# Spatial-gating mixer in layer B: v kept as one fp32 tensor and the token-mixing matmuls run in plain fp32 instead of split high and low float32r parts

A Trainium2 kernel in raw Bass, reviewed for correctness before it was run.

## The reference

~~~python
import jax, jax.numpy as jnp
from jax import lax
import numpy as np
D_MODEL = 1024
BATCH = 1
SEQ = 512
DEPTH = 2
EXPAND = 2
E_WIDTH = EXPAND * D_MODEL
CONV_W = 3
CHUNK = 128
SG_HEADS = 8
SG_HEAD_DIM = E_WIDTH // SG_HEADS
N_MIXERS = 2
N_A = (DEPTH + 1) // 2
N_B = DEPTH // 2
EPS = 1e-6
kernel_name = "hybrid_shortconv_gmlp_adaln_encoder"
def _rmsnorm(x, g):
    xf = x.astype(jnp.float32)
    y = xf * lax.rsqrt(jnp.mean(xf * xf, axis=-1, keepdims=True) + EPS)
    return (y * g.astype(jnp.float32)).astype(x.dtype)
def _layernorm(x, g, b):
    xf = x.astype(jnp.float32)
    mu = jnp.mean(xf, axis=-1, keepdims=True)
    var = jnp.mean(jnp.square(xf - mu), axis=-1, keepdims=True)
    y = (xf - mu) * lax.rsqrt(var + EPS)
    return (y * g.astype(jnp.float32) + b.astype(jnp.float32)).astype(x.dtype)
def _modulation(c, w_mod, b_mod):
    m = jax.nn.silu(c) @ w_mod + b_mod
    shift, scale, gate = jnp.split(m, 3, axis=-1)
    return shift[:, None, :], scale[:, None, :], gate[:, None, :]
def _short_conv_mixer(h, w_in, w_conv, w_out):
    proj = h @ w_in
    z, bg, cg, xh = jnp.split(proj, 4, axis=-1)
    y = cg * xh
    yp = jnp.pad(y, ((0, 0), (1, 1), (0, 0)))
    y = (yp[:, :-2] * w_conv[:, 0] + yp[:, 1:-1] * w_conv[:, 1]
         + yp[:, 2:] * w_conv[:, 2])
    y = bg * y * jax.nn.silu(z)
    return y @ w_out
def _spatial_gating_mixer(h, w_in, ln_g, ln_b, w_s, b_s, w_out):
    bsz, s, _ = h.shape
    proj = h @ w_in
    z = proj[..., :E_WIDTH]
    uv = jax.nn.gelu(proj[..., E_WIDTH:], approximate=False)
    u, v = jnp.split(uv, 2, axis=-1)
    v = _layernorm(v, ln_g, ln_b)
    vc = v.reshape(bsz, s // CHUNK, CHUNK, SG_HEADS, SG_HEAD_DIM)
    sv = jnp.einsum('gpq,bnqge->bnpge', w_s, vc) + b_s.T[None, None, :, :, None]
    sv = sv.reshape(bsz, s, E_WIDTH)
    y = u * sv * jax.nn.silu(z)
    return y @ w_out
def setup_inputs(seed: int = 0) -> dict:
    key = jax.random.key(seed)
    ks = jax.random.split(key, 16)
    f32 = jnp.float32
    D, E = D_MODEL, E_WIDTH
    x = jax.random.normal(ks[0], (BATCH, SEQ, D), f32)
    c = jax.random.normal(ks[1], (BATCH, D), f32)
    norm_g = 1.0 + 0.05 * jax.random.normal(ks[2], (DEPTH, D), f32)
    w_mod = 0.2 * D ** -0.5 * jax.random.normal(ks[3], (DEPTH, D, 3 * D), f32)
    b_mod = 0.02 * jax.random.normal(ks[4], (DEPTH, 3 * D), f32)
    a_w_in = D ** -0.5 * jax.random.normal(ks[5], (N_A, D, 4 * E), f32)
    a_w_conv = CONV_W ** -0.5 * jax.random.normal(ks[6], (N_A, E, CONV_W), f32)
    a_w_out = E ** -0.5 * jax.random.normal(ks[7], (N_A, E, D), f32)
    b_w_in = D ** -0.5 * jax.random.normal(ks[8], (N_B, D, 3 * E), f32)
    b_ln_g = 1.0 + 0.05 * jax.random.normal(ks[9], (N_B, E), f32)
    b_ln_b = 0.02 * jax.random.normal(ks[10], (N_B, E), f32)
    b_w_s = CHUNK ** -0.5 * jax.random.normal(ks[11], (N_B, SG_HEADS, CHUNK, CHUNK), f32)
    b_b_s = 1.0 + 0.1 * jax.random.normal(ks[12], (N_B, SG_HEADS, CHUNK), f32)
    b_w_out = E ** -0.5 * jax.random.normal(ks[13], (N_B, E, D), f32)
    final_g = 1.0 + 0.05 * jax.random.normal(ks[14], (D,), f32)
    return {"x": x, "c": c, "norm_g": norm_g, "w_mod": w_mod, "b_mod": b_mod,
            "a_w_in": a_w_in, "a_w_conv": a_w_conv, "a_w_out": a_w_out,
            "b_w_in": b_w_in, "b_ln_g": b_ln_g, "b_ln_b": b_ln_b,
            "b_w_s": b_w_s, "b_b_s": b_b_s, "b_w_out": b_w_out,
            "final_g": final_g}
def reference(x, c, norm_g, w_mod, b_mod, a_w_in, a_w_conv, a_w_out,
              b_w_in, b_ln_g, b_ln_b, b_w_s, b_b_s, b_w_out, final_g):
    for i in range(DEPTH):
        shift, scale, gate = _modulation(c, w_mod[i], b_mod[i])
        h = _rmsnorm(x, norm_g[i]) * (1.0 + scale) + shift
        j = i // N_MIXERS
        if i % N_MIXERS == 0:
            y = _short_conv_mixer(h, a_w_in[j], a_w_conv[j], a_w_out[j])
        else:
            y = _spatial_gating_mixer(h, b_w_in[j], b_ln_g[j], b_ln_b[j],
                                      b_w_s[j], b_b_s[j], b_w_out[j])
        x = x + gate * y
    return _rmsnorm(x, final_g)
_drawn_inputs = setup_inputs
def setup_inputs(seed=0):
    import zlib
    import numpy as np
    out = dict(_drawn_inputs(seed))
    spreads = {}
    factors = {'norm_g': 5.288, 'b_mod': 3.064, 'b_ln_g': 45.952, 'b_ln_b': 189.746, 'b_b_s': 23.921}
    for name, (base, spread) in spreads.items():
        noise = np.random.default_rng([zlib.crc32(name.encode()), seed]).standard_normal(out[name].shape)
        drawn = base * np.exp(spread * noise) if base else spread * noise
        out[name] = __import__('jax').numpy.asarray(drawn.astype(out[name].dtype))
    for name, factor in factors.items():
        out[name] = (out[name] * factor).astype(out[name].dtype)
    return out
~~~

## The kernel before

This version passed the check below.

Parts that the change does not touch are left out, as marked.

~~~python
from contextlib import ExitStack
import numpy as np
import concourse.bass as bass
from concourse import mybir
F32 = mybir.dt.float32
F32R = mybir.dt.float32r
ACT = mybir.ActivationFunctionType
ALU = mybir.AluOpType
P = 128
D = 1024
S = 512
E = 2048
KD = D // P
KE = E // P
NCH = S // P
HALF = S // 2
EPS = 1e-6
SLOT = 1024
RING = 4
N_RSQRT = 6
X_STEPS = KD + 2 + 1
SQUARES = KD + 2
SQ_STEPS = 1 + 6 + 2
SQ_START = 7
FREE = 2
WARM = (6, 2)
WARM_END = 8
LEAD = 0
AHEAD = 3
OFF = 6
PAIRS = KE // 2
DPAIRS = KD // 2
W_AOUT = 8
W_BV = W_AOUT + 4 * DPAIRS
W_BUZ = W_BV + 16
W_BOUT = W_BUZ + 4 * PAIRS
W_END = W_BOUT + 4 * DPAIRS
Q_MINUS_W = -5
BY_DMA = (3, 5, 4, 6, 7)
START_ORDER = (["s0"] * 4 + [0] + ["s1"] * 4 + [2, 1] + ["s2"] * 4 + [3] + ["s3"] * 4
               + [5, 4, 6, 7, "m0", "m1", "m2", "m3"])
S_AT = [[q for q, what in enumerate(START_ORDER) if what == f"s{kp}"] for kp in range(4)]
CUT_ORDER = [what for what in START_ORDER if not isinstance(what, str)]
Q_START = len(START_ORDER)
Q_RING = Q_START - 4
W_ROUNDS = len(CUT_ORDER) // RING
S_RING = 12
S_DIRECT = (2, 1, 0, 0)
WIDE = 120
WIDE_AT = 32
A_ORDER = ["m0", "m1", "m2", "m3", 0, 1, 2, 3, 4, 5, 6, 7]
Q_LATE = Q_START + len(A_ORDER) * (PAIRS - 1)
ORDER = ("Q1 Q5 Q6 Q2 Q7 Q4", "Q1 Q3 Q6 Q5 Q2 Q7 Q4", "Q1 Q3 Q6 Q5 Q2 Q7 Q4", "Q1 Q3 Q6 Q5 Q7 Q2 Q4 Q3")
PER_STEP = 28
NTH = {}
# ... lines 56 to 60 left out
N_W = 3584
LOOP_MODS = {1: 10, 2: 12, 3: 14, 4: 16, 5: 18, 6: 8, 7: 9}
AOUT_MODS = [[(13, 0), (13, 1)], [(15, 0), (15, 1), (17, 0), (17, 1)], [(19, 0), (19, 1), (11, 0), (11, 1)], []]
BOUT_MODS = [[(20, 0), (20, 1)], [(21, 0), (21, 1), (22, 0), (22, 1)], [(23, 0), (23, 1)]]
ACC_AT = {10: 0, 12: 1, 14: 2, 16: 3, 18: 4, 8: 5, 9: 6, 13: 7, 15: 8, 17: 9, 19: 0, 11: 1, 20: 0, 21: 1, 22: 2, 23: 3}
COLUMNS = [[[8, 9, 10, 12], [14, 16, 18, 13], [15, 17, 19, 11]], [[20], [21, 22], [23]]]
N_LOOP_MODS = 2 * len(LOOP_MODS)
# ... lines 68 to 73 left out
C_NORM = 0
C_BMOD = C_NORM + 2 * KD
C_C = C_BMOD + 6 * KD
C_LNG = C_C + KD
C_LNB = C_LNG + KE
C_FG = C_LNB + KE
C_CONV = C_FG + KD
N_COL = C_CONV + 3 * KE
def build(nc, stream, xt, cols_d, wst_d, bs_d, out):
    ctx = ExitStack()
    with ctx:
        def sb(name, shape, dt=F32):
            return ctx.enter_context(nc.sbuf_tensor(name, shape, dt))
        def sem(name):
            return ctx.enter_context(nc.semaphore(name))
# ... lines 89 to 109 left out
        pc = at_kb("pc", 192, [P, 2, 3, HALF])
        acc_a = at_kb("acc_a", 56, [P, 4, HALF])
        acc_b = at_kb("acc_b", 198, [P, 6, HALF])
        w_hi = at_kb("w_hi", 0, [P, RING, SLOT], F32R)
        w_lo = at_kb("w_lo", 16, [P, RING, SLOT], F32R)
        x = at_kb("x", 32, [P, KD, S])
        ws = at_kb("ws", 48, [P, 8, 2, P], F32R)
        vn_hi = at_kb("vn_hi", 56, [P, 2, S], F32R)
        y_hi = at_kb("y_hi", 92, [P, KE, S], F32R)
        y_lo = at_kb("y_lo", 124, [P, KE, S], F32R)
        raw_l = at_kb("raw_l", 60, [P, 4, SLOT])
        vn_lo = at_kb("vn_lo", 172, [P, 2, S], F32R)
        rs_bc = at_kb("rs_bc", 188, [P, 8 * P])
        bs_bc = at_kb("bs_bc", 192, [P, 8 * P])
        term = at_kb("term", 198, [P, 2, P])
        h_hi = at_kb("h_hi", 60, [P, KD, S], F32R)
        h_lo = at_kb("h_lo", 76, [P, KD, S], F32R)
        raw = at_kb("raw", 156, [P, RING, SLOT])
# ... lines 128 to 136 left out
        ln_rstd = sb("ln_rstd", [P, NCH])
        bstat = sb("bstat", [P, NCH, 4, 6])
        mv = sb("mv", [P, NCH, 2])
        ident = sb("ident", [P, P])
        minus_half = sb("minus_half", [P, NCH])
        ones = sb("ones", [P, P])
        ones_r = sb("ones_r", [P, P], F32R)
        def group_acc(group):
            k = ACC_AT[group]
            return acc_b[:, k, :] if k < 6 else acc_a[:, k - 6, :]
        pp = [ctx.enter_context(nc.psum_tensor(f"pp{b}", [P, S], F32)) for b in range(4)]
        p_aux = ctx.enter_context(nc.psum_tensor("p_aux", [P, 4, S], F32))
        p_small, p_rstd = p_aux[:, 0, :], p_aux[:, 1, :]
# ... lines 150 to 155 left out
        hi_cut = sem("hi_cut")
        blocks = sem("blocks")
        cols_in, x_in, ws_in, bs_in = sem("cols_in"), [sem(f"x_in{k}") for k in range(4)], sem("ws_in"), sem("bs_in")
        consts = sem("consts")
        sc_ready = sem("sc_ready")
        acc_used = sem("acc_used")
        ws_hi_cut, ws_cut = sem("ws_hi_cut"), sem("ws_cut")
        rs_summed = sem("rs_summed")
        sq_ready = sem("sq_ready")
        ms_in, s_used, wide_ready = [sem(f"ms_in{j}") for j in range(S_RING)], sem("s_used"), sem("wide_ready")
        conv_first = sem("conv_first")
        neg_w, w_lo_in = sem("neg_w"), [sem(f"w_lo_in{j}") for j in range(RING)]
        direct_done = sem("direct_done")
# ... lines 169 to 172 left out
        amp_ready = sem("amp_ready")
        h_scaled = sem("h_scaled")
        h_made, h_hi_cut, h_cut = sem("h_made"), sem("h_hi_cut"), sem("h_cut")
        cg_ready, xh_used, sz_ready, bg_used = sem("cg_ready"), sem("xh_used"), sem("sz_ready"), sem("bg_used")
        y_cut = sem("y_cut")
        x_updated = sem("x_updated")
        v_gelu, v_cut = sem("v_gelu"), sem("v_cut")
        u_gelu = sem("u_gelu")
        vn_cut, sv_done, sv_used = sem("vn_cut"), sem("sv_done"), sem("sv_used")
        z_silu = sem("z_silu")
        out_ready, out_sent = sem("out_ready"), sem("out_sent")
        dve_step = sem("dve_step")
        s_sum, s_hi_cut, s_cut = sem("s_sum"), sem("s_hi_cut"), sem("s_cut")
# ... lines 186 to 212 left out
        ALL = slice(0, S)
# ... lines 214 to 226 left out
        def last_bank(layer, half):
            return 2 * ((layer + 1 + half) % 2)
        def v_bank(st):
            return pp[(st + 2) % 4]
        p_half = [p_rstd, p_pair[0]]
        free_at_start = {"act": [u_gelu, z_silu], "pe": [sv_done, blocks],
                         "dve": [y_cut, x_updated, v_cut]}
        block = ctx.enter_context(nc.Block())
        @block.sync
        def _(sp):
            for k in range(4):
                sp.dma_start(x_s[:, 2 * k:2 * k + 2, :], xt[:, 2 * k:2 * k + 2, :]).then_inc(x_in[k], 16)
            for q, what in enumerate(START_ORDER[:Q_RING]):
# ... lines 240 to 272 left out
            for i in range(1, PAIRS):
                for g in range(2, 6 if i < PAIRS - 1 else 4):
# ... lines 275 to 279 left out
                    if g == 5:
                        load_mod(i + 1, 0)
            def load_late(w, known=False):
                if not known:
                    sp.wait_ge(consumed, w + (Q_MINUS_W - 3))
# ... lines 285 to 293 left out
            for g in (2, 3):
                pair_used(PAIRS - 1, g)
                for half in range(2):
                    load_late(W_AOUT + 2 * (g - 2) + half, known=True)
            sp.wait_ge(prod, PER_STEP * (PAIRS - 1))
            for k in range(4):
                sp.dma_start(x[:, 2 * k:2 * k + 2, :], xt[:, 2 * k:2 * k + 2, :]).then_inc(x_again, 16)
# ... lines 301 to 367 left out
        def _(act):
# ... lines 369 to 450 left out
            def conv_centre(i, u):
# ... lines 452 to 454 left out
                act.activation(work[:, u, :], tmp[:, 2 + u, :], ACT.Copy,
                               scale=cols[:, bass.ds(2 * i + (C_CONV + KE + u), 1)]).then_inc(conv_mid, 1)
            def silu_z(i, u):
                act.wait_ge(c_sum, of_pair(i, 2, 3, OFF + 2 + u))
# ... lines 459 to 461 left out
            for u in range(2):
                act.wait_ge(blocks, FREE + 9)
                act.activation(tmp[:, 2 + u, :], pp[u][:, :], ACT.Copy).then_inc(cg_ready, 1)
            cut_b11(1, 0, first=True)
            hi_b2(1, 0, first=True)
# ... lines 467 to 474 left out
            for u in range(2):
                act.wait_ge(blocks, FREE + 10 + u + 1)
                act.activation(tmp[:, u, :], p_pair[u][:, :], ACT.Silu).then_inc(sz_ready, 1)
            hi_s(3)
            def beside_first():
# ... lines 480 to 519 left out
            def cut_hi_first(w):
                act.wait_ge(landed[w % 4], 16 * (w // 4 + 15))
                act.wait_ge(prod, made(PAIRS - 1, 2, "Q3"))
                act.activation(w_hi[:, w % 4, :], raw[:, w % 4, :], ACT.Copy).then_inc(hi_cut, 1)
            def y_high(n, name):
                act.wait_ge(prod, made(PAIRS - 1, 3, name))
                act.wait_ge(y_made, n + 1)
                act.activation(y_hi[:, 2 * n:2 * n + 2, :], y32[:, 2 * n:2 * n + 2, :], ACT.Copy).then_inc(y_hi_cut, 1)
            beside_first()
            with act.Fori(1, PAIRS - 1) as i:
# ... lines 530 to 545 left out
            silu_z(last, 1)
            y_high(2, "Q7")
            y_high(3, "Q3")
            cut_hi_first(W_AOUT + 2)
            for n in range(4, PAIRS):
                y_high(n, "Q3")
            act.dma_start(rs_bc[:, :], wst_d[:, :]).then_inc(ws_in, 16)
            act.dma_start(bs_bc[:, :], bs_d[:, :]).then_inc(bs_in, 16)
            def square_x(layer, j):
                for u in range(2):
                    act.wait_ge(x_updated, 2 * j + (X_STEPS * layer + FREE + u + 2))
                    act.wait_ge(sq_added, 2 * j + (SQ_START + SQ_STEPS * layer + 1))
                    act.activation(tmp[:, 2 + u, :], x[:, bass.ds(2 * j + u, 1), :] if not isinstance(j, int)
                                   else x[:, 2 * j + u, :], ACT.Square).then_inc(sq_ready, 1)
            def square_half(layer, half):
                for u in range(2):
                    act.wait_ge(x_updated, X_STEPS * layer + FREE + 1 + 6 + 2 * half + u + 1)
                    if half == 1:
                        act.wait_ge(stat_sum, 2 * layer + 2)
                    act.activation(work[:, 1, HALF * u:HALF * (u + 1)], x[:, 6 + u, halves[half]],
                                   ACT.Square).then_inc(sq_ready, 1)
            for j in range(DPAIRS - 1):
                for s in range(4):
                    cut_hi_late(j + W_AOUT // 4, s)
                if j == 1:
                    act.wait_ge(ws_in, 16)
                    act.activation(ws[:, :, 0, :], rs_bc[:, :].rearrange("q (h p) -> q h p", p=P),
                                   ACT.Copy).then_inc(ws_hi_cut, 1)
                    act.wait_ge(consts, 3)
                    act.activation(ones_r[:, :], ones[:, :], ACT.Copy).then_inc(ws_hi_cut, 1)
                square_x(0, j)
            act.wait_ge(rs_summed, 1)
            for n in range(2):
                act.activation(rs_bc[:, n * S:(n + 1) * S], p_pair[n][:, :], ACT.Copy).then_inc(sv_used, 1)
            last = W_AOUT // 4 + DPAIRS - 1
            cut_hi_late(last, 0)
# ... lines 582 to 591 left out
            h_tiles(1, 2 * KD, range(6), halves[1])
            cut_hi_late(W_BV // 4, 1)
            h_tiles(1, 2 * KD, [6, 7], halves[1])
            def v_gelus(c, sts, wait):
                for st in sts:
                    act.wait_ge(*wait(st))
                    act.activation(tmp[:, st, :], v_bank(st)[:, :], ACT.Gelu).then_inc(v_gelu, 1)
            act.wait_ge(h_cut, 3 * KD)
            v_gelus(0, (0, 1), lambda st: (half_done, 4))
            for s in range(2, 4):
                cut_hi_late(W_BV // 4, s)
            v_gelus(0, (2, 3), lambda st: (blocks, FREE + 2 * W_BV + 6 + st - 1))
            with act.Fori(1, 4) as c:
                for s in range(4):
                    cut_hi_late(c + W_BV // 4, s)
                act.wait_ge(v_cut, 4 * c + FREE)
                v_gelus(c, range(NCH), lambda st: (blocks, 8 * c + (FREE + 2 * W_BV + 6 + st // 2 + 1)))
            with act.Fori(0, PAIRS) as i:
                for s in range(4):
                    cut_hi_late(i + W_BUZ // 4, s)
                    if s == 2:
                        act.wait_ge(v_cut, 16 + FREE)
                        act.wait_ge(y_cut, 2 * i + (PAIRS + FREE))
                        for u in range(2):
                            act.wait_ge(blocks, 8 * i + (FREE + 2 * W_BUZ + 2 + u + 1))
                            act.activation(tmp[:, 2 + u, :], pp[2 + u][:, :], ACT.Gelu).then_inc(u_gelu, 1)
                for u in range(2):
                    act.wait_ge(blocks, 8 * i + (FREE + 2 * W_BUZ + 6 + u + 1))
                    act.activation(tmp[:, u, :], pp[u][:, :], ACT.Silu).then_inc(z_silu, 1)
            with act.Fori(0, DPAIRS - 1) as j:
                for s in range(4):
# ... lines 623 to 628 left out
        def _(pe):
            for s in free_at_start["pe"]:
                pe.sem_inc(s, FREE)
            def unit(out, stationary, rhs_hi, rhs_lo, kts, first, last, beside=None):
                for n, kt in enumerate(kts):
                    hi, lo = stationary(n)
# ... lines 635 to 639 left out
                return mm
            def weights(ring, u, of=None):
                return lambda n: tuple(a[:, ring, 256 * n + P * u:256 * n + P * (u + 1)]
                                       for a in (of or (w_hi, w_lo)))
# ... lines 644 to 648 left out
            def column(layer, j, n):
# ... lines 650 to 657 left out
                if n == 2 * len(COLUMNS[layer][j]) - 1:
                    mm.then_inc(acc_used, 1)
            def half_sums(layer, half):
                pe.wait_ge(sq_added, SQ_START + SQ_STEPS * layer + 1 + 6 + half + 1)
# ... lines 662 to 665 left out
                for st in range(2):
                    mm = pe.matmul(p_half[half][:, st:st + 1], work[:, 1, HALF + P * st:HALF + P * (st + 1)],
                                   ones[:, 0:1], start=False, stop=True, skip_group_check=True)
                mm.then_inc(stat_sum, 1)
            def broadcast(out, n, at):
                pe.wait_ge(diag_ready, n)
                pe.matmul(out, ones[:, :], work[:, 0, at], start=True, stop=True).then_inc(rstd_bc, 1)
            def start_columns(kp):
                pe.wait_ge(s_used, 4 * (kp + 1) - sum(S_DIRECT[:kp + 1]))
                for t in range(4):
                    mm = pe.matmul(small(kp)[t], acc_s[:, kp % 2, P * t:P * (t + 1)], ones[:, 0:1],
                                   start=not S_DIRECT[kp], stop=True, skip_group_check=S_DIRECT[kp] > 0)
                mm.then_inc(acc_used, 1)
            def direct_columns(kp, j):
                slot, land = s_at(kp, j)
                pe.wait_ge(ms_in[slot], land)
                for n in range(2):
                    for t in range(4):
                        mm = pe.matmul(p_small[:, WIDE_AT + WIDE * t:WIDE_AT + WIDE * (t + 1)],
                                       raw_s[:, slot, S * n + P * t:S * n + P * (t + 1)], silu_w[:, 2 * j + n, :],
                                       start=j == 0 and n == 0 and t == 0, stop=False, skip_group_check=True)
                mm.then_inc(direct_done, 1)
            pe.wait_ge(consts, 3)
            pe.wait_ge(sq_ready, 1)
            keep_clock(WARM[0])
# ... lines 691 to 693 left out
            for st in range(NCH):
                mm = pe.matmul(p_rstd[:, st:st + 1], ssum[:, P * st:P * (st + 1)], ones[:, 0:1], start=True, stop=True)
            mm.then_inc(stat_sum, 1)
            direct_columns(0, 1)
            start_columns(0)
# ... lines 699 to 702 left out
            for kp in range(4):
                w = (0, 1, 3, 4)[kp]
                pe.wait_ge(*low_made(w))
                def part(b, u, n, stationary, moving, start, stop):
                    at = slice(S * n + P * (2 * b + u), S * n + P * (2 * b + u + 1))
                    return pe.matmul(pp[2 * b + u][:, :], stationary[:, w % 4, at], moving[:, 2 * kp + n, :],
# ... lines 709 to 743 left out
            def product(out, at, width, par, hi_of, lo_of, fresh):
                for k in range(4):
# ... lines 746 to 748 left out
                    mm = pe.matmul(out, lo, hi_of(k), start=False, stop=k == 3, skip_group_check=not fresh)
                mm.then_inc(prod, 1)
            def own(t, kh):
                return [lambda k, a=a: a[:, 4 * kh + k, halves[t]] for a in (h_hi, h_lo)]
# ... lines 753 to 811 left out
            def out_slot(layer, w0, j, s):
                pe.wait_ge(consumed, 4 * j + (w0 + s + Q_MINUS_W + 1))
                pe.wait_ge(y_cut, PAIRS * layer + (4, 2)[1 - layer] * (s + 1) + FREE)
            def out_product(layer, w0, j):
                for s in range(4):
                    out_slot(layer, w0, j, s)
                    for u in range(2):
                        if s == 0:
                            pe.wait_ge(x_updated, 2 * j + (X_STEPS * layer + FREE + u))
                        def beside(n):
                            if s == 3 and 4 * u + n < 2 * len(COLUMNS[layer][j]):
# ... lines 823 to 825 left out
            def last_out_product(layer, w0):
                for half in range(2):
                    for s in range(4):
                        out_slot(layer, w0, DPAIRS - 1, s)
                        for u in range(2):
                            if s == 0 and half == 1:
                                pe.wait_ge(x_updated, X_STEPS * layer + FREE + 6 + u)
                            mm = unit(pp[last_bank(layer, half) + u][:, 0:HALF], weights(s, u), rows(y_hi, halves[half]),
                                      rows(y_lo, halves[half]), range(4 * s, 4 * s + 4), s == 0, s == 3)
                            if half == 1:
                                mm.then_inc(blocks, 1)
                            elif s == 3:
                                mm.then_inc(half_done, 1)
                            if half == 1 and s == 0 and u == 1:
                                half_sums(layer, 0)
                            if half == 1 and s == 1 and u == 1:
                                broadcast(p_half[0][:, 0:HALF], 2 * layer + 3, slice(0, HALF))
            for j in range(DPAIRS - 1):
                if j == 0:
                    pe.wait_ge(copied, OFF + 3 * 4 * (PAIRS - 1))
                    pe.wait_ge(c_sum, OFF + 3 * 4 * (PAIRS - 1) - 3)
                out_product(0, W_AOUT, j)
            pe.wait_ge(ws_cut, 1)
            pe.wait_ge(ws_hi_cut, 2)
            for n in range(2):
                for part in range(2):
                    mm = pe.matmul(p_pair[n].rearrange("q (h p) -> q h p", p=P), ones_r[:, :],
                                   ws[:, 4 * n:4 * n + 4, part, :], start=part == 0, stop=part == 1)
            mm.then_inc(rs_summed, 1)
            pe.wait_ge(c_sum, OFF + 3 * 4 * (PAIRS - 1))
            last_out_product(0, W_AOUT)
            def v_tile(st, s, n):
                kt = 2 * s + n
                left_hi, left_lo = (a[:, kt, P * st:P * (st + 1)] for a in (h_hi, h_lo))
# ... lines 860 to 863 left out
            for half in range(2):
                if half == 0:
                    pe.wait_ge(x_updated, X_STEPS + FREE - 2)
                else:
                    pe.wait_ge(x_updated, X_STEPS + FREE)
                for s in range(4):
                    pe.wait_ge(consumed, W_BV + s + Q_MINUS_W + 1)
                    for n in range(2):
                        pe.wait_ge(h_cut, KD * (1 + half) + 2 * s + n + 1)
                        for st in (2 * half, 2 * half + 1):
                            mm = v_tile(st, s, n)
                            if half == 1 and n == 1:
                                mm.then_inc(blocks, 1)
                    if half == 0 and s == 1:
                        pe.wait_ge(sv_used, 2)
# ... lines 879 to 881 left out
                if half == 0:
                    mm.then_inc(half_done, 2)
            with pe.Fori(1, 4) as c:
                for s in range(4):
                    pe.wait_ge(consumed, 4 * c + (W_BV + s + Q_MINUS_W + 1))
                    for st in range(NCH):
                        if s == 0:
                            pe.wait_ge(v_gelu, 4 * c + (st - 3))
                        for n in range(2):
                            mm = v_tile(st, s, n)
                        if st % 2:
                            mm.then_inc(blocks, 1)
            pe.wait_ge(v_gelu, 14)
            with pe.Fori(0, PAIRS) as i:
                for s in range(4):
# ... lines 897 to 899 left out
                    if s == 2:
                        pe.wait_ge(v_gelu, 16)
                        pe.wait_ge(z_silu, 2 * i + FREE)
                    if s == 3:
                        pe.wait_ge(sv_used, 2 * i + 2)
                        for u in range(2):
                            for n in range(NCH):
                                pe.wait_ge(vn_cut, 4 * i + (n + 1))
                                at = slice(P * n, P * (n + 1))
                                o = p_aux[:, 2 * u + n // 2, 256 * (n % 2):256 * (n % 2 + 1)]
                                pe.matmul(o.rearrange("p (a e) -> p a e", a=2), vn_hi[:, u, at],
                                          ws[:, bass.ds(i, 1), :, :].rearrange("q h a p -> q (h a) p"),
                                          start=True, stop=False)
                                mm = pe.matmul(o[:, 0:P], vn_lo[:, u, at],
                                               ws[:, bass.ds(i, 1), 0, :].rearrange("q h p -> q (h p)"),
                                               start=False, stop=True)
                            mm.then_inc(sv_done, 1)
                    for u in range(2):
                        unit(pp[2 * (1 - s // 2) + u][:, :], weights(s, u), rows(h_hi), rows(h_lo),
                             range(4 * (s % 2), 4 * (s % 2) + 4), s % 2 == 0, s % 2 == 1).then_inc(blocks, 1)
            pe.wait_ge(u_gelu, KE + FREE)
            pe.wait_ge(sv_used, 2 + KE)
# ... lines 922 to 930 left out
        def _(dve):
# ... lines 932 to 935 left out
            at = [0]
            def step(ins):
                ins.then_inc(dve_step, 1)
                at[0] = at[0] + 1
                return at[0]
            def after(n):
                dve.wait_ge(dve_step, n)
            def loop(start, end, steps, body):
                base = at[0]
                with dve.Fori(start, end) as i:
# ... lines 946 to 950 left out
            def cut_lo(n, slot, hi=w_hi, lo=w_lo):
                dve.wait_ge(hi_cut, n)
                dve.tensor_tensor(lo[:, slot[0], :], raw[:, slot[1], :], f32(hi[:, slot[0], :]),
                                  ALU.subtract).then_inc(consumed, 1)
            def cut_lo_start(w):
                cut_lo(CUT_ORDER.index(w) + 1, (w % 4, w_at(w)[0]), w_hi_s, w_lo_s)
# ... lines 957 to 976 left out
            def start_tiles(kp, *kts):
                for kt in kts:
                    start_tile(kp, kt)
            def mod_half(src, landed_at, group, half, n, wait_acc=None):
                dve.wait_ge(*landed_at)
                if wait_acc is not None:
                    dve.wait_ge(acc_used, wait_acc)
                if half:
# ... lines 985 to 1009 left out
            def add_squares(layer, ready, n, src, where):
                dve.wait_ge(sq_ready, ready + (KD + SQUARES * layer))
                dve.wait_ge(sq_added, n + (SQ_START + SQ_STEPS * layer))
                dve.tensor_tensor(ssum[:, where], ssum[:, where], src, ALU.add).then_inc(sq_added, 1)
            def rsqrt(k, src, scale, n):
                dve.tensor_scalar(variance[:, 0:n], src, scale, EPS, ALU.mult, ALU.add).then_inc(var_ready, 1)
# ... lines 1016 to 1292 left out
            def update_x(layer, j):
                for u in range(2):
# ... lines 1295 to 1297 left out
                    dve.scalar_tensor_tensor(out=xa, in0=pp[2 * layer + u][:, :], scalar=gate(layer, 2 * j + u), in1=xa,
                                             op0=ALU.mult, op1=ALU.add).then_inc(x_updated, 1)
                for u in range(2):
                    add_squares(layer, 2 * j + (u + 1), 2 * j + (u + 1), tmp[:, 2 + u, :], ALL)
            def update_half(layer, half):
                w = (W_AOUT, W_BOUT)[layer]
                for u in range(2):
# ... lines 1305 to 1309 left out
                    dve.scalar_tensor_tensor(out=xa, in0=pp[last_bank(layer, half) + u][:, 0:HALF],
                                             scalar=gate(layer, 6 + u), in1=xa,
                                             op0=ALU.mult, op1=ALU.add).then_inc(x_updated, 1)
                    if u == 0 and layer == 1:
                        add_half(layer, half)
            def add_half(layer, half):
                add_squares(layer, 6 + 2 * half + 1, 6 + half + 1, work[:, 1, 0:HALF], halves[half])
            def start_rstd(k, half):
                dve.wait_ge(stat_sum, k if k < 4 else k - 1)
                rsqrt(k, p_half[half][:, 0:2], 1.0 / D, 2)
            def add_bias(col, src, used, nth):
                dve.wait_ge(acc_used, used)
                dve.tensor_tensor(mod[:, col:col + src[1] - src[0]], p_small[:, src[0]:src[1]],
                                  cols[:, C_BMOD + col:C_BMOD + col + src[1] - src[0]], ALU.add).then_inc(mod_read, 1)
                dve.wait_ge(mod_read, nth)
            for j in range(DPAIRS - 1):
                for s in range(4):
                    if j == 0 and s < 2:
                        y_low(4 + 2 * s)
                        y_low(5 + 2 * s)
                    cut_lo_late(j + W_AOUT // 4, s)
                    for group, half in AOUT_MODS[j][2 * s:2 * s + 2]:
                        late_mod(group, half)
                if j == 1:
                    dve.wait_ge(ws_hi_cut, 1)
                    dve.tensor_tensor(ws[:, :, 1, :], rs_bc[:, :].rearrange("q (h p) -> q h p", p=P),
                                      f32(ws[:, :, 0, :]), ALU.subtract).then_inc(ws_cut, 1)
                if j == 0:
                    add_bias(2 * KD, (0, 6), 5, 1)
                    dve.wait_ge(x_again, 64)
                update_x(0, j)
            n = W_AOUT // 4 + DPAIRS - 1
            cut_lo_late(n, 0)
# ... lines 1343 to 1375 left out
                if kp < 2:
                    dve.wait_ge(h_cut, 2 * KD + 2 * kp + 2)
                    scale_pair(kp + 2, half1, halves[1])
                if kp == 2:
                    cut_lo_late(W_BV // 4, 1)
            def v_parts(c, sts):
                n = {}
                for st in sts:
                    dve.wait_ge(v_gelu, 4 * c + (st + 1))
                    step(dve.bn_stats(bstat[:, st, bass.ds(c, 1), :], tmp[:, st, :]))
                    n[st] = step(dve.tensor_scalar(y_hi[:, bass.ds(4 * c, 4), P * st:P * (st + 1)],
                                                   tmp[:, st, :].rearrange("p (m e) -> p m e", e=P), 1.0, None,
                                                   ALU.mult))
                    if st > sts[0]:
                        v_low(c, st - 1, n)
                v_low(c, sts[-1], n)
            def v_low(c, st, n):
                after(n[st])
                dve.tensor_tensor(y_lo[:, bass.ds(4 * c, 4), P * st:P * (st + 1)],
                                  tmp[:, st, :].rearrange("p (m e) -> p m e", e=P),
                                  f32(y_hi[:, bass.ds(4 * c, 4), P * st:P * (st + 1)]),
                                  ALU.subtract).then_inc(v_cut, 1)
            def layer_b_v(c):
                for s in range(4):
                    cut_lo_late(c + W_BV // 4, s)
                v_parts(c, range(NCH))
            v_parts(0, range(2))
            for s in range(2, 4):
                cut_lo_late(W_BV // 4, s)
            v_parts(0, range(2, NCH))
            loop(1, 4, 2 * NCH, layer_b_v)
            for st in range(NCH):
                step(dve.bn_aggr(mv[:, st, :], bstat[:, st, :, :]))
            after(at[0])
            rsqrt(4, mv[:, :, 1], 1.0, NCH)
            dve.wait_ge(power_ready, 4)
            after(step(dve.tensor_copy(ln_rstd[:, :], rstd[:, :])))
            dve.wait_ge(bs_in, 16)
            dve.wait_ge(sv_used, 2)
            def layer_b_uz(i):
                cut_lo_late(i + W_BUZ // 4, 0)
                dve.wait_ge(v_cut, 16 + FREE)
                dve.wait_ge(sv_done, 2 * i + FREE)
                dve.wait_ge(y_cut, 2 * i + (PAIRS + FREE))
                vt = work[:, :, :].rearrange("p a (b e) -> p a b e", e=P)
                n, k = [], []
                for st in range(NCH):
                    src_hi, src_lo = (a[:, bass.ds(2 * i, 2), P * st:P * (st + 1)] for a in (y_hi, y_lo))
                    n.append(step(dve.scalar_tensor_tensor(out=vt[:, :, st, :], in0=f32(src_hi),
                                                           scalar=mv[:, st, 0:1], in1=f32(src_lo),
                                                           op0=ALU.subtract, op1=ALU.add)))
                for st in range(NCH):
                    after(n[st])
                    k.append(step(dve.tensor_scalar(vn_hi[:, :, P * st:P * (st + 1)], vt[:, :, st, :],
                                                    ln_rstd[:, st:st + 1], None, ALU.mult)))
                cut_lo_late(i + W_BUZ // 4, 1)
                for st in range(NCH):
                    after(k[st])
                    dve.scalar_tensor_tensor(out=vn_lo[:, :, P * st:P * (st + 1)], in0=vt[:, :, st, :],
                                             scalar=ln_rstd[:, st:st + 1],
                                             in1=f32(vn_hi[:, :, P * st:P * (st + 1)]),
                                             op0=ALU.mult, op1=ALU.subtract).then_inc(vn_cut, 1)
                n = []
                for u in range(2):
                    n.append(step(dve.scalar_tensor_tensor(
                        out=term[:, u, :], in0=rs_bc[:, bass.ds(P * i, P)],
                        scalar=cols[:, bass.ds(2 * i + (C_LNB + u), 1)], in1=bs_bc[:, bass.ds(P * i, P)],
                        op0=ALU.mult, op1=ALU.add)))
                cut_lo_late(i + W_BUZ // 4, 2)
                dve.wait_ge(vn_cut, 4 * i + 4)
                mixed = [p_aux[:, 2 * u:2 * u + 2, :].rearrange("p b (n a e) -> p (b n) a e", a=2, e=P) for u in range(2)]
                gain = [cols[:, bass.ds(2 * i + (C_LNG + u), 1)] for u in range(2)]
                out = [work[:, u, :].rearrange("p (b e) -> p b e", e=P) for u in range(2)]
                for u in range(2):
                    dve.wait_ge(sv_done, 2 * i + (FREE + u + 1))
                    after(n[u])
                    tb = term[:, u, :].unsqueeze(1).broadcast_to([P, NCH, P])
                    n[u] = step(dve.scalar_tensor_tensor(out=out[u], in0=mixed[u][:, :, 0, :], scalar=gain[u], in1=tb,
                                                         op0=ALU.mult, op1=ALU.add))
                for u in range(2):
                    after(n[u])
                    dve.scalar_tensor_tensor(out=out[u], in0=mixed[u][:, :, 1, :], scalar=gain[u], in1=out[u],
                                             op0=ALU.mult, op1=ALU.add).then_inc(sv_used, 1)
                n = []
                for u in range(2):
                    dve.wait_ge(sv_used, 2 * i + (2 + u + 1))
                    dve.wait_ge(u_gelu, 2 * i + (FREE + u + 1))
                    n.append(step(dve.tensor_tensor(work[:, u, :], work[:, u, :], tmp[:, 2 + u, :], ALU.mult)))
                cut_lo_late(i + W_BUZ // 4, 3)
                for u in range(2):
                    after(n[u])
                    dve.wait_ge(z_silu, 2 * i + (FREE + u + 1))
                    n[u] = step(dve.tensor_tensor(work[:, u, :], work[:, u, :], tmp[:, u, :], ALU.mult))
                cut_y(i, dve_step, n[0] - 1)
            loop(0, PAIRS, 4 + 4 + 2 + 2 + 2 + 2 + 2, layer_b_uz)
            dve.sem_inc(x_updated, 1)
            for j in range(DPAIRS - 1):
                for s in range(4):
                    cut_lo_late(j + W_BOUT // 4, s)
                    if s < 2:
                        for group, half in BOUT_MODS[j][2 * s:2 * s + 2]:
# ... lines 1477 to 1530 left out
def kernel(x, c, norm_g, w_mod, b_mod, a_w_in, a_w_conv, a_w_out, b_w_in, b_ln_g, b_ln_b, b_w_s, b_b_s, b_w_out,
# ... lines 1532 to 1546 left out
    args = [nc.dram_tensor(f"in_{n}", v.shape, F32, kind="ExternalInput").ap() for n, v in arrays.items()]
    out = nc.dram_tensor("out_t", (P, KD, S), F32, kind="ExternalOutput").ap()
# ... lines 1549 to 1552 left out
~~~

## The change

The change drops the high/low float32r split around the spatial gating. ACT writes gelu(v) in fp32 straight into `y32`, one DVE instruction per chunk normalizes it into `vn`, and PE multiplies `vn` by `ws` with one fp32 matmul per chunk and column tile. `ws` is loaded by DMA straight into its place, so the copies that cut it, `ones_r`, `vn_lo` and the semaphores `v_cut`, `ws_cut` and `ws_hi_cut` go away. DVE should lose many instructions and ACT a few, and the mixed result needs only two PSUM banks.

~~~diff
--- before.py
+++ after.py
@@ -112,14 +112,13 @@
         acc_b = at_kb("acc_b", 198, [P, 6, HALF])
         w_hi = at_kb("w_hi", 0, [P, RING, SLOT], F32R)
         w_lo = at_kb("w_lo", 16, [P, RING, SLOT], F32R)
         x = at_kb("x", 32, [P, KD, S])
-        ws = at_kb("ws", 48, [P, 8, 2, P], F32R)
-        vn_hi = at_kb("vn_hi", 56, [P, 2, S], F32R)
+        ws = at_kb("ws", 48, [P, 8, P])
+        vn = at_kb("vn", 56, [P, 2, S])
         y_hi = at_kb("y_hi", 92, [P, KE, S], F32R)
         y_lo = at_kb("y_lo", 124, [P, KE, S], F32R)
         raw_l = at_kb("raw_l", 60, [P, 4, SLOT])
-        vn_lo = at_kb("vn_lo", 172, [P, 2, S], F32R)
         rs_bc = at_kb("rs_bc", 188, [P, 8 * P])
         bs_bc = at_kb("bs_bc", 192, [P, 8 * P])
         term = at_kb("term", 198, [P, 2, P])
         h_hi = at_kb("h_hi", 60, [P, KD, S], F32R)
@@ -139,9 +138,8 @@
         mv = sb("mv", [P, NCH, 2])
         ident = sb("ident", [P, P])
         minus_half = sb("minus_half", [P, NCH])
         ones = sb("ones", [P, P])
-        ones_r = sb("ones_r", [P, P], F32R)
         def group_acc(group):
             k = ACC_AT[group]
             return acc_b[:, k, :] if k < 6 else acc_a[:, k - 6, :]
         pp = [ctx.enter_context(nc.psum_tensor(f"pp{b}", [P, S], F32)) for b in range(4)]
@@ -158,9 +156,8 @@
         cols_in, x_in, ws_in, bs_in = sem("cols_in"), [sem(f"x_in{k}") for k in range(4)], sem("ws_in"), sem("bs_in")
         consts = sem("consts")
         sc_ready = sem("sc_ready")
         acc_used = sem("acc_used")
-        ws_hi_cut, ws_cut = sem("ws_hi_cut"), sem("ws_cut")
         rs_summed = sem("rs_summed")
         sq_ready = sem("sq_ready")
         ms_in, s_used, wide_ready = [sem(f"ms_in{j}") for j in range(S_RING)], sem("s_used"), sem("wide_ready")
         conv_first = sem("conv_first")
@@ -175,9 +172,9 @@
         h_made, h_hi_cut, h_cut = sem("h_made"), sem("h_hi_cut"), sem("h_cut")
         cg_ready, xh_used, sz_ready, bg_used = sem("cg_ready"), sem("xh_used"), sem("sz_ready"), sem("bg_used")
         y_cut = sem("y_cut")
         x_updated = sem("x_updated")
-        v_gelu, v_cut = sem("v_gelu"), sem("v_cut")
+        v_gelu = sem("v_gelu")
         u_gelu = sem("u_gelu")
         vn_cut, sv_done, sv_used = sem("vn_cut"), sem("sv_done"), sem("sv_used")
         z_silu = sem("z_silu")
         out_ready, out_sent = sem("out_ready"), sem("out_sent")
@@ -229,9 +226,9 @@
         def v_bank(st):
             return pp[(st + 2) % 4]
         p_half = [p_rstd, p_pair[0]]
         free_at_start = {"act": [u_gelu, z_silu], "pe": [sv_done, blocks],
-                         "dve": [y_cut, x_updated, v_cut]}
+                         "dve": [y_cut, x_updated]}
         block = ctx.enter_context(nc.Block())
         @block.sync
         def _(sp):
             for k in range(4):
@@ -548,9 +545,9 @@
             y_high(3, "Q3")
             cut_hi_first(W_AOUT + 2)
             for n in range(4, PAIRS):
                 y_high(n, "Q3")
-            act.dma_start(rs_bc[:, :], wst_d[:, :]).then_inc(ws_in, 16)
+            act.dma_start(ws[:, :, :].rearrange("q h p -> q (h p)"), wst_d[:, :]).then_inc(ws_in, 16)
             act.dma_start(bs_bc[:, :], bs_d[:, :]).then_inc(bs_in, 16)
             def square_x(layer, j):
                 for u in range(2):
                     act.wait_ge(x_updated, 2 * j + (X_STEPS * layer + FREE + u + 2))
@@ -566,14 +563,8 @@
                                    ACT.Square).then_inc(sq_ready, 1)
             for j in range(DPAIRS - 1):
                 for s in range(4):
                     cut_hi_late(j + W_AOUT // 4, s)
-                if j == 1:
-                    act.wait_ge(ws_in, 16)
-                    act.activation(ws[:, :, 0, :], rs_bc[:, :].rearrange("q (h p) -> q h p", p=P),
-                                   ACT.Copy).then_inc(ws_hi_cut, 1)
-                    act.wait_ge(consts, 3)
-                    act.activation(ones_r[:, :], ones[:, :], ACT.Copy).then_inc(ws_hi_cut, 1)
                 square_x(0, j)
             act.wait_ge(rs_summed, 1)
             for n in range(2):
                 act.activation(rs_bc[:, n * S:(n + 1) * S], p_pair[n][:, :], ACT.Copy).then_inc(sv_used, 1)
@@ -594,24 +585,24 @@
             h_tiles(1, 2 * KD, [6, 7], halves[1])
             def v_gelus(c, sts, wait):
                 for st in sts:
                     act.wait_ge(*wait(st))
-                    act.activation(tmp[:, st, :], v_bank(st)[:, :], ACT.Gelu).then_inc(v_gelu, 1)
+                    part = y32[:, 4 * c:4 * c + 4, P * st:P * (st + 1)] if isinstance(c, int) else \
+                        y32[:, bass.ds(4 * c, 4), P * st:P * (st + 1)]
+                    act.activation(part, v_bank(st)[:, :].rearrange("p (m e) -> p m e", e=P), ACT.Gelu).then_inc(v_gelu, 1)
             act.wait_ge(h_cut, 3 * KD)
             v_gelus(0, (0, 1), lambda st: (half_done, 4))
             for s in range(2, 4):
                 cut_hi_late(W_BV // 4, s)
             v_gelus(0, (2, 3), lambda st: (blocks, FREE + 2 * W_BV + 6 + st - 1))
             with act.Fori(1, 4) as c:
                 for s in range(4):
                     cut_hi_late(c + W_BV // 4, s)
-                act.wait_ge(v_cut, 4 * c + FREE)
                 v_gelus(c, range(NCH), lambda st: (blocks, 8 * c + (FREE + 2 * W_BV + 6 + st // 2 + 1)))
             with act.Fori(0, PAIRS) as i:
                 for s in range(4):
                     cut_hi_late(i + W_BUZ // 4, s)
                     if s == 2:
-                        act.wait_ge(v_cut, 16 + FREE)
                         act.wait_ge(y_cut, 2 * i + (PAIRS + FREE))
                         for u in range(2):
                             act.wait_ge(blocks, 8 * i + (FREE + 2 * W_BUZ + 2 + u + 1))
                             act.activation(tmp[:, 2 + u, :], pp[2 + u][:, :], ACT.Gelu).then_inc(u_gelu, 1)
@@ -844,14 +835,12 @@
                 if j == 0:
                     pe.wait_ge(copied, OFF + 3 * 4 * (PAIRS - 1))
                     pe.wait_ge(c_sum, OFF + 3 * 4 * (PAIRS - 1) - 3)
                 out_product(0, W_AOUT, j)
-            pe.wait_ge(ws_cut, 1)
-            pe.wait_ge(ws_hi_cut, 2)
+            pe.wait_ge(ws_in, 16)
             for n in range(2):
-                for part in range(2):
-                    mm = pe.matmul(p_pair[n].rearrange("q (h p) -> q h p", p=P), ones_r[:, :],
-                                   ws[:, 4 * n:4 * n + 4, part, :], start=part == 0, stop=part == 1)
+                mm = pe.matmul(p_pair[n].rearrange("q (h p) -> q h p", p=P), ones[:, :], ws[:, 4 * n:4 * n + 4, :],
+                               start=True, stop=True)
             mm.then_inc(rs_summed, 1)
             pe.wait_ge(c_sum, OFF + 3 * 4 * (PAIRS - 1))
             last_out_product(0, W_AOUT)
             def v_tile(st, s, n):
@@ -905,15 +894,11 @@
                         for u in range(2):
                             for n in range(NCH):
                                 pe.wait_ge(vn_cut, 4 * i + (n + 1))
                                 at = slice(P * n, P * (n + 1))
-                                o = p_aux[:, 2 * u + n // 2, 256 * (n % 2):256 * (n % 2 + 1)]
-                                pe.matmul(o.rearrange("p (a e) -> p a e", a=2), vn_hi[:, u, at],
-                                          ws[:, bass.ds(i, 1), :, :].rearrange("q h a p -> q (h a) p"),
-                                          start=True, stop=False)
-                                mm = pe.matmul(o[:, 0:P], vn_lo[:, u, at],
-                                               ws[:, bass.ds(i, 1), 0, :].rearrange("q h p -> q (h p)"),
-                                               start=False, stop=True)
+                                mm = pe.matmul(p_aux[:, u, at], vn[:, u, at],
+                                               ws[:, bass.ds(i, 1), :].rearrange("q h p -> q (h p)"), start=True,
+                                               stop=True)
                             mm.then_inc(sv_done, 1)
                     for u in range(2):
                         unit(pp[2 * (1 - s // 2) + u][:, :], weights(s, u), rows(h_hi), rows(h_lo),
                              range(4 * (s % 2), 4 * (s % 2) + 4), s % 2 == 0, s % 2 == 1).then_inc(blocks, 1)
@@ -1329,12 +1314,8 @@
                         y_low(5 + 2 * s)
                     cut_lo_late(j + W_AOUT // 4, s)
                     for group, half in AOUT_MODS[j][2 * s:2 * s + 2]:
                         late_mod(group, half)
-                if j == 1:
-                    dve.wait_ge(ws_hi_cut, 1)
-                    dve.tensor_tensor(ws[:, :, 1, :], rs_bc[:, :].rearrange("q (h p) -> q h p", p=P),
-                                      f32(ws[:, :, 0, :]), ALU.subtract).then_inc(ws_cut, 1)
                 if j == 0:
                     add_bias(2 * KD, (0, 6), 5, 1)
                     dve.wait_ge(x_again, 64)
                 update_x(0, j)
@@ -1378,33 +1359,22 @@
                     scale_pair(kp + 2, half1, halves[1])
                 if kp == 2:
                     cut_lo_late(W_BV // 4, 1)
             def v_parts(c, sts):
-                n = {}
                 for st in sts:
                     dve.wait_ge(v_gelu, 4 * c + (st + 1))
-                    step(dve.bn_stats(bstat[:, st, bass.ds(c, 1), :], tmp[:, st, :]))
-                    n[st] = step(dve.tensor_scalar(y_hi[:, bass.ds(4 * c, 4), P * st:P * (st + 1)],
-                                                   tmp[:, st, :].rearrange("p (m e) -> p m e", e=P), 1.0, None,
-                                                   ALU.mult))
-                    if st > sts[0]:
-                        v_low(c, st - 1, n)
-                v_low(c, sts[-1], n)
-            def v_low(c, st, n):
-                after(n[st])
-                dve.tensor_tensor(y_lo[:, bass.ds(4 * c, 4), P * st:P * (st + 1)],
-                                  tmp[:, st, :].rearrange("p (m e) -> p m e", e=P),
-                                  f32(y_hi[:, bass.ds(4 * c, 4), P * st:P * (st + 1)]),
-                                  ALU.subtract).then_inc(v_cut, 1)
+                    part = y32[:, 4 * c:4 * c + 4, P * st:P * (st + 1)] if isinstance(c, int) else \
+                        y32[:, bass.ds(4 * c, 4), P * st:P * (st + 1)]
+                    step(dve.bn_stats(bstat[:, st, bass.ds(c, 1), :], part))
             def layer_b_v(c):
                 for s in range(4):
                     cut_lo_late(c + W_BV // 4, s)
                 v_parts(c, range(NCH))
             v_parts(0, range(2))
             for s in range(2, 4):
                 cut_lo_late(W_BV // 4, s)
             v_parts(0, range(2, NCH))
-            loop(1, 4, 2 * NCH, layer_b_v)
+            loop(1, 4, NCH, layer_b_v)
             for st in range(NCH):
                 step(dve.bn_aggr(mv[:, st, :], bstat[:, st, :, :]))
             after(at[0])
             rsqrt(4, mv[:, :, 1], 1.0, NCH)
@@ -1413,49 +1383,29 @@
             dve.wait_ge(bs_in, 16)
             dve.wait_ge(sv_used, 2)
             def layer_b_uz(i):
                 cut_lo_late(i + W_BUZ // 4, 0)
-                dve.wait_ge(v_cut, 16 + FREE)
                 dve.wait_ge(sv_done, 2 * i + FREE)
                 dve.wait_ge(y_cut, 2 * i + (PAIRS + FREE))
-                vt = work[:, :, :].rearrange("p a (b e) -> p a b e", e=P)
-                n, k = [], []
                 for st in range(NCH):
-                    src_hi, src_lo = (a[:, bass.ds(2 * i, 2), P * st:P * (st + 1)] for a in (y_hi, y_lo))
-                    n.append(step(dve.scalar_tensor_tensor(out=vt[:, :, st, :], in0=f32(src_hi),
-                                                           scalar=mv[:, st, 0:1], in1=f32(src_lo),
-                                                           op0=ALU.subtract, op1=ALU.add)))
-                for st in range(NCH):
-                    after(n[st])
-                    k.append(step(dve.tensor_scalar(vn_hi[:, :, P * st:P * (st + 1)], vt[:, :, st, :],
-                                                    ln_rstd[:, st:st + 1], None, ALU.mult)))
+                    at_st = slice(P * st, P * (st + 1))
+                    dve.tensor_scalar(vn[:, :, at_st], y32[:, bass.ds(2 * i, 2), at_st], mv[:, st, 0:1],
+                                      ln_rstd[:, st:st + 1], ALU.subtract, ALU.mult).then_inc(vn_cut, 1)
                 cut_lo_late(i + W_BUZ // 4, 1)
-                for st in range(NCH):
-                    after(k[st])
-                    dve.scalar_tensor_tensor(out=vn_lo[:, :, P * st:P * (st + 1)], in0=vt[:, :, st, :],
-                                             scalar=ln_rstd[:, st:st + 1],
-                                             in1=f32(vn_hi[:, :, P * st:P * (st + 1)]),
-                                             op0=ALU.mult, op1=ALU.subtract).then_inc(vn_cut, 1)
                 n = []
                 for u in range(2):
                     n.append(step(dve.scalar_tensor_tensor(
                         out=term[:, u, :], in0=rs_bc[:, bass.ds(P * i, P)],
                         scalar=cols[:, bass.ds(2 * i + (C_LNB + u), 1)], in1=bs_bc[:, bass.ds(P * i, P)],
                         op0=ALU.mult, op1=ALU.add)))
                 cut_lo_late(i + W_BUZ // 4, 2)
-                dve.wait_ge(vn_cut, 4 * i + 4)
-                mixed = [p_aux[:, 2 * u:2 * u + 2, :].rearrange("p b (n a e) -> p (b n) a e", a=2, e=P) for u in range(2)]
                 gain = [cols[:, bass.ds(2 * i + (C_LNG + u), 1)] for u in range(2)]
-                out = [work[:, u, :].rearrange("p (b e) -> p b e", e=P) for u in range(2)]
                 for u in range(2):
                     dve.wait_ge(sv_done, 2 * i + (FREE + u + 1))
                     after(n[u])
                     tb = term[:, u, :].unsqueeze(1).broadcast_to([P, NCH, P])
-                    n[u] = step(dve.scalar_tensor_tensor(out=out[u], in0=mixed[u][:, :, 0, :], scalar=gain[u], in1=tb,
-                                                         op0=ALU.mult, op1=ALU.add))
-                for u in range(2):
-                    after(n[u])
-                    dve.scalar_tensor_tensor(out=out[u], in0=mixed[u][:, :, 1, :], scalar=gain[u], in1=out[u],
+                    dve.scalar_tensor_tensor(out=work[:, u, :].rearrange("p (b e) -> p b e", e=P),
+                                             in0=p_aux[:, u, :].rearrange("p (b e) -> p b e", e=P), scalar=gain[u], in1=tb,
                                              op0=ALU.mult, op1=ALU.add).then_inc(sv_used, 1)
                 n = []
                 for u in range(2):
                     dve.wait_ge(sv_used, 2 * i + (2 + u + 1))
@@ -1466,9 +1416,9 @@
                     after(n[u])
                     dve.wait_ge(z_silu, 2 * i + (FREE + u + 1))
                     n[u] = step(dve.tensor_tensor(work[:, u, :], work[:, u, :], tmp[:, u, :], ALU.mult))
                 cut_y(i, dve_step, n[0] - 1)
-            loop(0, PAIRS, 4 + 4 + 2 + 2 + 2 + 2 + 2, layer_b_uz)
+            loop(0, PAIRS, 2 + 2 + 2 + 2, layer_b_uz)
             dve.sem_inc(x_updated, 1)
             for j in range(DPAIRS - 1):
                 for s in range(4):
                     cut_lo_late(j + W_BOUT // 4, s)
~~~

## The check

The check is the build for the chip, then a run in the instruction-level simulator with its race detector on. The run must end, and the outputs must be finite and agree with the reference within bounds. The ways it can end:

A. it passes
B. a data race: two accesses to the same memory (SBUF, PSUM or DRAM) that nothing orders, a PSUM bank conflict among them
C. a semaphore race: a wait that different increments can meet, or an increment or clear that is not ordered with a wait and can change what the wait sees
D. deadlock or hang: instructions wait on each other for ever, whether the build finds the cycle, the simulator stops, or the run times out
E. NaN or inf turns up in an output or on the way
F. wrong values: finite, but they differ from the reference by more than the check allows
G. a read of memory that was never written or still holds another tile's data, or an access out of bounds
H. the build refuses the kernel: no space, an operand or instruction that the hardware rules do not allow, or a check of the builder such as low-precision accumulation
I. the chip stops the program with an error

## The review, before the run

**`ws` DMA, now earlier in this region.** ACT used to write 48–56 KB at `j == 1`. Now `act.dma_start(ws[...], wst_d)` lands in 48–52 KB right after the `y_high(n, "Q3")` calls.
- In layer A, 0–56 KB appears to hold the product operands: N_W = 3584 floats is 14 KB, and four such buffers make 56 KB.
- ACT has by then passed `made(PAIRS - 1, 3, "Q3")`. Q3 ends the last order, so every product is done. It has also passed `y_made` 8, which covers DVE.
- `x` ends at 48 KB and `acc_a` starts at 56 KB. PE waits `ws_in` 16 for the single DMA.

**Row-sum matmul into `p_pair`.** The removed `ws_cut` wait also ordered PE behind DVE's last PSUM reads, because the full `c_sum` wait only follows later.
- `out_product(0, W_AOUT, 2)` still waits `x_updated` up to 2·2+2+1 = 7, which is `update_x(0, 1)`. That is later in DVE order than the removed subtraction.
- That update follows `add_squares`, which waits for ACT's squares, so ACT is covered too. `copied` is waited for explicitly.
- `ones` is covered by PE's own `consts` 3.

**`y32` as the home of v.** Its address is not shown. It is filled during the layer A loop, while `y_hi` must wait for products, so it is almost certainly the bytes of `y_lo`.
- ACT's first write waits `half_done` 4. That comes after layer A's last out product on PE, the last reader of those bytes.
- Each (c, st) has its own place, so dropping `v_cut` before the gelus leaves no reuse.
- DVE has waited `v_gelu` 16 before the uz loop.
- `cut_y(i)` overwrites tiles 2i and 2i+1. Their reads signalled `vn_cut`, PE waited for it, and DVE waited `sv_done`. Later heads are untouched.

**`tmp`.** v no longer passes through it. ACT's first u gelu still follows `h_cut` 3·KD and `y_cut` 10; later trips wait `y_cut` 2i+10.

**`vn`.** DVE waits `sv_done` 2i+2 before rewriting. There are four `vn_cut` increments per trip, matching PE's 4i+n+1.

**PSUM for the mix.**
- u now uses `p_aux` bank u, four 128-column blocks, each with start and stop. A later start clears the bank's written bits but leaves the data, as the Trainium skill's PSUM page says.
- DVE reads bank 0 while PE fills bank 1. The next trip waits `sv_used` 2i+2 before either.
- The old code ended with bits set in columns 256–511 of banks 0 and 1; the new code sets only 384–511. Later `column` and `half_sums` writes therefore meet no newly set bit there.
- Bank 2 is no longer cleared in the loop. `half_sums(0, 1)` already follows the row-sum matmul that sets the whole bank, so it must begin with a start of its own.

**Step counts.** The uz trip has term 2, u product 2, z product 2 and `cut_y` 2, so 8 = `2 + 2 + 2 + 2`. The v loop has one `bn_stats` per chunk, so `NCH`. `sv_used` still rises by 2 per trip. `term` is rewritten only after those waits.

**Deadlock.** The order of `cut_lo_late` 0, 1, 2, then sv, then 3 is unchanged, and only waits were removed or shortened.

**Layout and numerics.**
- `y32[:, 4c+m, 128·st+e]` has the old layout.
- (v−mean)·rstd, then gain·(Wv) + ln_b·rowsum + b_s, is the reference formula.
- Both matmul operands are F32, so precision does not fall. The moving width is 512 at most. The two pointer scalars are both F32, and DVE has one PSUM input.

**Least trusted place.** `bn_stats(..., part)` now takes a [128, 4, 128] strided view where it took [128, 512]. The stream order and count of 512 are unchanged, so flattening gives the same statistics; a builder or simulator that treats the middle dimension as groups would object. Next is the early `ws` DMA, because the layer A buffer map is not visible.

A 85%, B 5%, C 1%, D 1%, E 1%, F 3%, G 1%, H 3%, I 0%

Forecast: A

## The result

The version failed with a data race.

~~~text
RaceCondition: Single-core race (core 0)
READ(bstat) without proper synchronization with prior op WRITE(bstat) which is DVE instruction #598, but this READ is only synchronized with DVE instructions through #594.
Prior Instruction I-4709 : DVE BNStats out=[dt.float32@bstat_set:R[DVE_tmp_4720][[96, 128], [1, 6]]] in=[dt.float32@y32_66_set:R[DVE_tmp_4714][[8192, 128], [512, 4], [1, 128]]]  update:S[dve_step]++1
Current Instruction I-4772 : DVE BNStatsAggregate out=[dt.float32@mv_set:[[8, 128], [1, 2]]] in=[dt.float32@bstat_set:[[96, 128], [1, 24]]]  update:S[dve_step]++1
~~~

## The repair

A later version passed the same check. Against the failing version:

~~~diff
--- before.py
+++ after.py
@@ -1369,18 +1369,20 @@
                 for s in range(4):
                     cut_lo_late(c + W_BV // 4, s)
                 v_parts(c, range(NCH))
             v_parts(0, range(2))
             for s in range(2, 4):
                 cut_lo_late(W_BV // 4, s)
             v_parts(0, range(2, NCH))
             loop(1, 4, NCH, layer_b_v)
             for st in range(NCH):
+                if st == 0:
+                    after(at[0])
                 step(dve.bn_aggr(mv[:, st, :], bstat[:, st, :, :]))
             after(at[0])
             rsqrt(4, mv[:, :, 1], 1.0, NCH)
             dve.wait_ge(power_ready, 4)
             after(step(dve.tensor_copy(ln_rstd[:, :], rstd[:, :])))
             dve.wait_ge(bs_in, 16)
             dve.wait_ge(sv_used, 2)
             def layer_b_uz(i):
                 cut_lo_late(i + W_BUZ // 4, 0)
~~~

## Why

**The fault.** `bstat` is written and read on DVE, and the change removed the only printed wait that made the last trip's writes complete before the reads. The writer is now the whole body of `v_parts` after its `v_gelu` wait:

`step(dve.bn_stats(bstat[:, st, bass.ds(c, 1), :], part))`

The reader follows the loop directly:

`step(dve.bn_aggr(mv[:, st, :], bstat[:, st, :, :]))`

`step` only increments `dve_step`; waiting for it is the job of `after`. Between the last `bn_stats` and the first `bn_aggr` no `after` is left.

**Why the old version was ordered.** Each chunk took two steps, `bn_stats` and then the `tensor_scalar` that made `y_hi`. `v_low` then called `after(n[st])`, where `n[st]` is the step number of that `tensor_scalar`. The last call, `v_low(c, sts[-1], n)`, waited for the last step of the trip, so all four `bn_stats` of the trip were covered. That wait was written for `y_hi`, but it also protected `bstat`. It went away when `v_low` was deleted as part of the split.

**How the message comes about.** DVE still learns of its own earlier work through other engines. In the last trip, c = 3:
- Before its first gelu, ACT waits on `blocks` for the seventh of the trip's eight increments, which PE makes at s = 3.
- PE reaches s = 3 only after `consumed` 4·3 + (24 + 3 − 5 + 1) = 35, which is the trip's first low cut on DVE, since the cuts run `AHEAD` = 3 slots ahead.
- DVE's `v_gelu` waits therefore cover everything up to that cut, the earlier trips' `bn_stats` included.
- The four `bn_stats` of the last trip come after it, and no printed wait between them and the first `bn_aggr` covers them.

The tool says the read is synchronized "only ... through #594" while the write is #598. The gap of four fits the trip's other three low cuts followed by its first `bn_stats`; the output does not establish that. The register operands in the named write (`R[DVE_tmp_4720]`, `R[DVE_tmp_4714]`) show that it is the loop's instruction. The peeled trip indexes `y32` statically.

**The repair.** The added lines are `if st == 0:` and `after(at[0])`. At that point `at[0]` is the number of the last step traced so far, so DVE waits until every `bn_stats` has completed and only then issues the first `bn_aggr`. One wait serves all four chunks, since the other three `bn_aggr` follow in the same queue. This is a cure, not a silencing: it puts a completion wait between the writes and the reads. The existing `after(at[0])` below the loop orders `mv` for `rsqrt`; it sat behind the reads and could not help.

The repair contains nothing else. The strided view given to `bn_stats`, the `ws` DMA, the `p_aux` layout and the step counts `NCH` and `2 + 2 + 2 + 2` are unchanged in the version that passed.

**Not settled.** Which `st` the named write belongs to is not printed, but the gap of four fits chunk 0, and the printed read shows no offset, which fits chunk 0 too. The body of `loop` is only partly printed.

## On a chip

The Trainium skill's VectorE page says that the drain between DVE instructions does not make a same-engine read-after-write safe, and reports stale reads on trn2 where the two were consecutive. It also reports that one intervening DVE op removed the effect in the cases measured; here three DVE instructions stand between each chunk's last `bn_stats` and its `bn_aggr`, so wrong statistics may well never appear. No chip run is shown and `bn_stats` is not among the measured cases, so the missing order is real but the harm is unproven.

## The review in hindsight

The review missed the fault. Its step-count paragraph says "The v loop has one `bn_stats` per chunk, so `NCH`". That checks how far `dve_step` rises, not whether anything waits for it.

Under deadlock it notes that "only waits were removed or shortened" which is a fair argument about deadlock but says nothing about races: removed waits are where a race can enter. The review followed up those on `v_cut` and `ws_cut`, but not the deleted `after(n[st])` in `v_low`, and `bstat` is never examined as a buffer with a writer and a reader.

The printed lines were enough to point at it, although part of `loop` is left out. `step` increments without waiting, `v_parts` no longer reaches an `after` through `v_low`, and `bn_aggr` follows `loop(1, 4, NCH, layer_b_v)` with no wait on `dve_step` before it. The review did name `bn_stats(..., part)` as the least trusted place, but for its strided input view, which the repaired version keeps and which passed.

## What to carry to other kernels

When a change deletes an instruction together with the wait in front of it, list everything that wait had ordered, not just the operand it was written for. Here the wait on `dve_step` for the `tensor_scalar` also covered the `bn_stats` issued before it on the same engine. In hand-synchronized code, check each same-engine write and read pair for a completion wait: program order is not one, and an increment that nobody waits for orders nothing. Look first at a read right after a loop, because earlier trips may be covered through other engines while the last trip is not.
